# A change to a kernel

A Trainium2 kernel in Tile. Each change is traced through the code before it is run; then its result is given, and at the end why.

## The inputs

From the reference program:

~~~python
D_MODEL = 1024
BATCH = 1
SEQ = 1024
DEPTH = 1
CHUNK = 64
N_META = 16
Q_BLOCK = 128
N_PAD = Q_BLOCK - N_META
PREFIX = N_PAD + N_META
MIX_WIDTH = D_MODEL
RET_HEADS = 4
RET_DV = (MIX_WIDTH // 2) // RET_HEADS
RET_DK = RET_DV // 2
FOX_HEADS = 8
FOX_DH = (MIX_WIDTH // 2) // FOX_HEADS
D_FF = 2816
CONV_W = 3
ROPE_BASE = 10000.0
EPS = 1e-6
NEG = -1e30
RET_QK = RET_HEADS * RET_DK
RET_V = RET_HEADS * RET_DV
FOX_W = FOX_HEADS * FOX_DH
SPLIT_POINTS = (RET_QK, 2 * RET_QK, 2 * RET_QK + RET_V, 2 * RET_QK + 2 * RET_V,
                2 * RET_QK + 2 * RET_V + FOX_W, 2 * RET_QK + 2 * RET_V + 2 * FOX_W,
                2 * RET_QK + 2 * RET_V + 3 * FOX_W)
IN_WIDTH = 2 * RET_QK + 2 * RET_V + 3 * FOX_W + FOX_HEADS
kernel_name = "hymba_retention_fox_convffn_block"
_drawn_inputs = setup_inputs
def setup_inputs(seed: int = 0) -> dict:
    key = jax.random.key(seed)
    ks = jax.random.split(key, 13)
    f32 = jnp.float32
    return {
        "x": jax.random.normal(ks[0], (BATCH, SEQ, D_MODEL), f32),
        "meta_tokens": jax.random.normal(ks[1], (N_META, D_MODEL), f32),
        "attn_norm_g": 1.0 + 0.02 * jax.random.normal(ks[2], (DEPTH, D_MODEL), f32),
        "w_in": jax.random.normal(ks[3], (DEPTH, D_MODEL, IN_WIDTH), f32) * D_MODEL ** -0.5,
        "fox_forget_b": jax.random.uniform(ks[4], (DEPTH, FOX_HEADS), f32, 1.0, 5.0),
        "ret_norm_g": 1.0 + 0.02 * jax.random.normal(ks[5], (DEPTH, RET_V), f32),
        "w_out": jax.random.normal(ks[6], (DEPTH, MIX_WIDTH, D_MODEL), f32) * MIX_WIDTH ** -0.5,
        "ffn_norm_g": 1.0 + 0.02 * jax.random.normal(ks[7], (DEPTH, D_MODEL), f32),
        "w_up": jax.random.normal(ks[8], (DEPTH, D_MODEL, 2 * D_FF), f32) * D_MODEL ** -0.5,
        "conv_w": jax.random.normal(ks[9], (DEPTH, CONV_W, D_FF), f32) * CONV_W ** -0.5,
        "conv_b": 0.02 * jax.random.normal(ks[10], (DEPTH, D_FF), f32),
        "w_down": jax.random.normal(ks[11], (DEPTH, D_FF, D_MODEL), f32) * D_FF ** -0.5,
        "final_norm_g": 1.0 + 0.02 * jax.random.normal(ks[12], (D_MODEL,), f32),
    }
def setup_inputs(seed=0):
    import zlib
    import numpy as np
    out = dict(_drawn_inputs(seed))
    spreads = {}
    factors = {'attn_norm_g': 2.919,
     'ret_norm_g': 6.514,
     'ffn_norm_g': 4.136,
     'conv_b': 6.086,
     'final_norm_g': 2.891}
    for name, (base, spread) in spreads.items():
        noise = np.random.default_rng([zlib.crc32(name.encode()), seed]).standard_normal(out[name].shape)
        drawn = base * np.exp(spread * noise) if base else spread * noise
        out[name] = __import__('jax').numpy.asarray(drawn.astype(out[name].dtype))
    for name, factor in factors.items():
        out[name] = (out[name] * factor).astype(out[name].dtype)
    return out
~~~

## The kernel

This version passes the check below. Parts that the changes do not touch are left out, as marked.

~~~python
from contextlib import ExitStack, nullcontext
import numpy as np
import concourse.bass as bass
import concourse.tile as tile
from concourse import mybir
from concourse.bass import bass_isa
from concourse._compat import with_exitstack
F32 = mybir.dt.float32
F32R = mybir.dt.float32r
AF = mybir.ActivationFunctionType
ALU = mybir.AluOpType
PSUM = bass.MemoryType.PSUM
DRAM = bass.MemoryType.DRAM
P = 128
NM = 16
NF = 1024
NT = NM + NF
Q0 = 14
NQ = NT - Q0
KT = 8
NH_R = 4
NH_F = 8
NFT = 22
EPS = 1e-6
NEG = -1e30
CH_Q = [(0, 342), (342, 342), (684, 342)]
CX_T = [(0, 272), (272, 256), (528, 256), (784, 256)]
CX_Q = [(0, 258), (258, 256), (514, 256), (770, 256)]
TT = [(0, NM)] + [(NM + P * j, P) for j in range(8)]
KTILES = [(P * j, min(P, NT - P * j)) for j in range(9)]
S_AG, S_FG, S_LG, S_RG = 0, 8, 16, 24
S_CW, S_CB, S_FB, S_END = 28, 94, 116, 124
FX = {}
# ... lines 34 to 41 left out
RVW = [520, 512]
CHUNKS = [(14, 242), (256, 256), (512, 256), (768, 272)]
CW = 272
XG = [0, NM + 256, NM+512, NM+768, NT]
XT = [0, 3, 5, 7, 9]
RVE = "dve"
GL = [0, 0, 1, 1]
W1 = [1, 1, 1, 1, 1, 1, 1, 1]
XB = 4
RV = 3
LW = [[max(0, q + n - max(q, P * j)) for j in range(9) if P * j < q + n] for q, n in CHUNKS]
GRP = 2
RA, SR = 3, (6, 7, 9, 10)
NATIVE = (2, 3)
NA = 6
NB_ = 0
RB = 2
AHEAD = 1
ND = CHUNKS[3][0] - Q0
GP = 3
WARM = 9
WAB = 2
W0P = 3
NM_ = 2
SCALE = [[], [], [0, 1], [4, 5]]
SC6 = 1
SCP = 0
FIN = 1
FCH = [(512, 512), (0, 256), (256, 256)]
NP = NFT // 2
SU, SPR = 3, 6
NW = 514
AHEAD_W = 5
HALF = (258, 256)
PROD = ("A11", "S1", "S2", "S3", "S4", "A12", "A22")
TOKS = ("B11", "T1", "T2", "T3", "B22", "B21", "T4")
@with_exitstack
def tile_hymba_block(ctx, tc, xt, xn, wrv0, wrv1, wft, wout, wup, wdn, small, cst, rope, dtab, out):
    nc = tc.nc
    act, dve, pool, pe, sp = nc.scalar, nc.vector, nc.gpsimd, nc.tensor, nc.sync
    def f(t):
        return t.bitcast(F32)
    def mk(es, name, bufs=1, **kw):
        return es.enter_context(tc.tile_pool(name=name, bufs=bufs, reuse_waits="tile", **kw))
    cp = mk(ctx, "const")
    dr = ctx.enter_context(tc.tile_pool(name="dram", bufs=1, space=DRAM))
# ... lines 88 to 92 left out
    mix_d = [dr.tile([P, NQ], F32, name=f"mix{k}") for k in range(KT)]
    def bank(pl):
        n = names[id(pl)]
        return pl.tile([P, 512], F32, tag=n, name=n)
    sm = cp.tile([P, S_END], F32, name="sm")
    idf = cp.tile([P, P], F32, name="idf")
    idr = cp.tile([P, P], F32R, name="idr")
    ones = cp.tile([P, 1], F32, name="ones")
    epsc = cp.tile([P, 1], F32, name="epsc")
    msk = cp.tile([P, P], F32R, name="msk")
    c_d = dr.tile([3, 9 * NH_F * P], F32, name="c_d")
    rts = [cp.tile([P, 9], F32, name=f"rts{i}") for i in range(len(XG) - 1)]
    r9 = cp.tile([P, 9], F32, name="r9")
    rT = cp.tile([9, P], F32, name="rT")
    def split(hi, lo, src, eng_lo):
        act.copy(hi, src)
        eng_lo.tensor_tensor(lo, src, f(hi), op=ALU.subtract)
# ... lines 110 to 112 left out
    def xbuf(ci, name):
        return xp.tile([P, KT * 272 if ci == 0 else 2 * NQ], F32R, tag="x0" if ci == 0 else "xc", name=name,
                       bufs=2 if ci == 0 else 6)
    xc = [[xbuf(ci, f"x{e}{ci}")[:, :KT * (b - a)].rearrange("p (k n) -> p k n", k=KT) for e in "hl"]
          for ci, (a, b) in enumerate(zip(XG, XG[1:]))]
    def X(e, k, a, n):
        ci = max(i for i in range(4) if XG[i] <= a)
        return xc[ci][e][:, k, a - XG[ci]:a - XG[ci] + n]
    wb = ExitStack()
    wf = mk(wb, "wf", 2)
    rb = wf.tile([P, NT], F32, name="rb", bufs=1)
    wge = ExitStack()
    wg = mk(wge, "wg", 2)
    def stage(nm, dt=F32):
        return sp_.tile([P, NT], dt, tag="st", name=nm)
    def load_ft(name, eng_lo, after=None):
        off = FX[name]
        hs, ls = [], []
        for half in range(2):
            raw = wf.tile([P, 512], F32, tag="raw", name="f_raw", bufs=RB)
            with tc.issue_after(after.ins) if after is not None else nullcontext():
                sp.dma_start(raw, wft[:, off + half * 512:off + (half + 1) * 512])
            h = wg.tile([P, 4, P], F32R, tag="fh", name="f_hi")
            l = wg.tile([P, 4, P], F32R, tag="fl", name="f_lo")
# ... lines 137 to 140 left out
    def proj_t(unit, chunks, t0):
        hs, ls = unit
        pss = []
        for a, n in chunks:
            pss.append(bank(pj)[:, :n])
            for k in range(KT):
                w_h, w_l = hs[k // 4][:, k % 4, :], ls[k // 4][:, k % 4, :]
                for i, (w_, e) in enumerate(((w_h, 0), (w_h, 1), (w_l, 0))):
                    pe.matmul(pss[-1], lhsT=w_, rhs=X(e, k, t0 + a, n),
                              start=(k == 0 and i == 0), stop=(k == KT - 1 and i == 2))
            yield pss[-1], (a, n)
    def proj_n(wt, k, ps, t0, c0, w):
        w_h, w_l = wt[k]
        x_h, x_l = X(0, k, t0, P), X(1, k, t0, P)
        pe.matmul(ps[:, :w], lhsT=x_h, rhs=w_h[:, c0:c0 + w], start=(k == 0), stop=False)
        pe.matmul(ps[:, :w], lhsT=x_h, rhs=w_l[:, c0:c0 + w], start=False, stop=False)
        pe.matmul(ps[:, :w], lhsT=x_l, rhs=w_h[:, c0:c0 + w], start=False, stop=(k == KT - 1))
    def load_rv(p, wr, pool_, k):
        w = RVW[p]
        raw = pool_.tile([P, 520], F32, tag="raw", name="rv_raw", bufs=RV)
        sp.dma_start(raw[:, :w], (wrv0, wrv1)[p][:, k * w:(k + 1) * w])
        h = wr.tile([P, 520], F32R, tag="rh", name="rv_hi", bufs=8)
        l = wr.tile([P, 520], F32R, tag="rl", name="rv_lo", bufs=8)
        split(h[:, :w], l[:, :w], raw[:, :w], (dve if RVE == "dve" or (RVE == "mix" and k % 2) else pool) if p == 0 else (dve, pool)[W1[k]])
        return h, l
    def forget_gates(bb, z):
        n = 9 * NH_F
        zf = z.rearrange("p a b -> p (a b)")
        t1, t2, t3, t4 = [bb.tile([P, n], F32, tag=f"fg{i}", name=f"fg{i}") for i in range(4)]
# ... lines 170 to 182 left out
        tri = bb.tile([P, 2 * P], F32, tag="tri", name="tri")
# ... lines 184 to 187 left out
        cs = bb.tile([P, n], F32, tag="fg3", name="cs")
        cp_ = bb.tile([P, n], F32, tag="fg1", name="cp")
# ... lines 190 to 196 left out
        ct = bb.tile([P, 2 * P], F32, tag="tri", name="ct")
        for i in range(3):
            c_ = bb.tile([P, n], F32R, tag="fg0", name="cpc")
# ... lines 200 to 206 left out
    sq_d = [dr.tile([P, NQ], F32, name=f"sq{s}") for s in range(2)]
    def head_sum(h, rs_, sq, c_):
        pool.partition_all_reduce(rs_, sq, P, bass_isa.ReduceOp.add)
        sp.dma_start(ro_d[h][:, c_], rs_[0:1, :])
    def retention(p, wt, ps_first):
        rw = RVW[p] - 256
        ots = [gp.tile([P, NQ], F32, tag="g", name="ot") for _ in range(2)]
        dts = []
        for s in range(2):
            dt = bk.tile([P, 514], F32, tag="dt", name="dt", bufs=2)
            sp.dma_start(dt, dtab[2 * p + s])
            dts.append(dt)
        rss = [bb.tile([P, P], F32, tag="rs", name="rs", bufs=2) for _ in range(2)]
        r2s = [None, None]
        if p == 0:
            z = bk.tile([P, 9, NH_F], F32, tag="z", name="z")
            pool.memset(z, 200.0)
        ev = [0]
        for b in range(4):
# ... lines 226 to 232 left out
            for j in js:
                t0, r = TT[j]
                tb = bk.tile([P, 384], F32, tag="ropet", name="ropet", bufs=3)
                sp.dma_start(tb[:r], rope[p, :r, j * 384:(j + 1) * 384])
                if ps_first is not None and b == 0:
                    ps = ps_first[0][j]
                else:
# ... lines 240 to 242 left out
                y = bk.tile([P, 4, 2, 32], F32, tag="ry", name="ry", bufs=2)
# ... lines 244 to 249 left out
                t1 = bk.tile([P, 4, 2, 32], F32, tag="rt1", name="rt1", bufs=2)
                t2 = bk.tile([P, 4, 2, 32], F32, tag="rt2", name="rt2", bufs=2)
# ... lines 252 to 256 left out
                nq = bk.tile([P, 384], F32R, tag="nq", name="nq", bufs=4)
                nk = bk.tile([P, 4, 64], F32R, tag="nk", name="nk", bufs=5)
# ... lines 259 to 266 left out
            for nm in ("ka", "qa", "ql", "kb", "qb"):
                if nm != "ql":
                    ops[nm] = bk.tile([P, CW], F32R, tag=nm, name=nm, bufs=2)
                def src(j, r):
                    nkf = nks[j].rearrange("p a b -> p (a b)")
                    return {"ka": nkf[:r, 0:P], "kb": nkf[:r, P:256], "qa": nqs[j][:r, 0:P],
                            "qb": nqs[j][:r, P:256], "ql": nqs[j][:r, 256:384]}[nm]
# ... lines 274 to 285 left out
            for j in js:
                t0, r = TT[j]
                if ps_first is not None and b == 0:
                    ps = ps_first[1][j]
                else:
# ... lines 291 to 293 left out
                vn = bk.tile([P, 2, 2, P], F32R, tag="vn", name="vn", bufs=5)
# ... lines 295 to 300 left out
            for s in range(2):
# ... lines 302 to 306 left out
                for (j, q_) in keys:
# ... lines 308 to 313 left out
                    sf = bb.tile([P, 258], F32, tag="sf", name="sf", bufs=2)
                    sh = bb.tile([P, 258], F32R, tag="sh", name="sh", bufs=3)
                    sl = bb.tile([P, 258], F32R, tag="sl", name="sl", bufs=3)
# ... lines 317 to 337 left out
                if b < 3:
# ... lines 339 to 344 left out
                    R = rss[s]
                    tmp = bb.tile([P, P], F32, tag="rtmp", name="rtmp", bufs=1)
# ... lines 347 to 354 left out
                    r2 = bb.tile([P, P], F32R, tag=f"r2{s}", name="r2", bufs=2)
# ... lines 356 to 360 left out
        def fin():
            for s in range(2):
                h = 2 * p + s
                sq = bb.tile([P, NQ], F32, tag="rsq", name="rsq") if p == 0 else stage("rsq")[:, :NQ]
                act.activation(sq, ots[s], AF.Square)
                if p == 1:
                    sqs.append(sq)
                    sp.dma_start(mix_d[h], ots[s])
                else:
                    sp.dma_start(sq_d[s], sq)
            if p == 0:
                forget_gates(bb, z)
# ... lines 373 to 378 left out
    qz = [[bk.tile([P, CW], F32R, name=f"qz{i}{s}") for s in range(2)] for i in range(2)]
# ... lines 380 to 382 left out
    warm = cp.tile([P, 1], F32, name="warm")
# ... lines 384 to 386 left out
    XW = max(b - a for a, b in zip(XG, XG[1:]))
    lx = []
    wt0 = []
    zt = xsp.tile([P, 640], F32R, name="zt")
# ... lines 391 to 400 left out
    def load_x(k, gi):
        c0, c1 = XG[gi], XG[gi + 1]
        n = c1 - c0
        xs = xsp.tile([P, XW], F32, tag="xs", name="xs", bufs=XB)[:, :n]
        lx.append(sp.dma_start(xs, xt[:, k * NT + c0:k * NT + c1]))
        if gi == 0:
            wt0.append(load_rv(0, wr, xsp, k))
        g = sm[:, S_AG + k:S_AG + k + 1]
        act.activation(xc[gi][0][:, k, :], xs, AF.Copy, scale=g)
        dve.scalar_tensor_tensor(xc[gi][1][:, k, :], xs, g, f(xc[gi][0])[:, k, :], op0=ALU.mult, op1=ALU.subtract)
    def rt_cols(gi):
        tiles = TT[XT[gi]:XT[gi + 1]]
        n = len(tiles)
        r_ = rts[gi][:, XT[gi]:XT[gi] + n]
        for i, (t0, r) in enumerate(tiles):
            xr = xsp.tile([P, 1024], F32, tag="xr", name="xr", bufs=2)
            lx.append(sp.dma_start(xr[:r], xn[t0:t0 + r, :]))
            act.activation(xr[:r], xr[:r], AF.Square, accum_out=r_[:r, i:i + 1])
        act.activation(r_, r_, AF.Sqrt, bias=epsc, scale=1.0 / 1024)
        dve.reciprocal(r_, r_)
# ... lines 421 to 439 left out
    ro_d = [dr.tile([1, NQ], F32, name=f"ro{h}") for h in range(4)]
    def norms():
        for i, r in enumerate(rts):
            dve.tensor_copy(r9[:, XT[i]:XT[i + 1]], r[:, XT[i]:XT[i + 1]])
        rb_d = dr.tile([1, NT], F32, name="rb_d")
        ps = bank(pv)
        pe.transpose(ps[:9, :P], r9, idf)
        act.copy(rT, ps[:9, :P])
        sp.dma_start(rb_d[:, 0:NM], rT[0:1, 0:NM])
        sp.dma_start(rb_d[:, NM:].rearrange("o (j p) -> (o j) p", p=P), rT[1:9, :])
        sp.dma_start(rb, rb_d.to_broadcast([P, NT]))
# ... lines 451 to 453 left out
    mixg_d = [dr.tile([P, NQ], F32, name=f"mixg{h}") for h in range(7)]
    def gate(h, gt, o, late=False):
        for ps, (a, n) in proj_t(load_ft(f"rg{h}", (dve, pool)[GL[h]], lx[-1] if h == 0 else None), CX_Q, Q0):
            dve.tensor_tensor(gt[:, a:a + n], ps, rb[:, Q0 + a:Q0 + a + n], op=ALU.mult)
        act.activation(gt, gt, AF.Silu)
        if late:
            sp.dma_start(o, ro_d[h].to_broadcast([P, NQ]))
            dve.tensor_tensor(gt, gt, o, op=ALU.mult)
            sp.dma_start(o, mix_d[h])
        dve.scalar_tensor_tensor(gt, gt, sm[:, S_RG + h:S_RG + h + 1], o, op0=ALU.mult, op1=ALU.mult)
        sp.dma_start(mixg_d[h] if late else mix_d[h], gt)
    EARLY = 6
    units_w = ["fq0", "fk0", "fv0", "fq1", "fk1", "fv1", "rg2", "fq2", "fk2", "fv2", "rg3", "fq3", "fk3", "fv3"] + [f"wo{d}" for d in range(KT)]
    raws, wts, qst, kst = {}, {}, {}, {}
    def w_dma(u):
        if u < len(units_w):
            nm = units_w[u]
            src = wout[int(nm[2])] if nm[:2] == "wo" else wft[:, FX[nm]:FX[nm] + KT * P]
            raws[u] = []
            for hf in range(2):
                n = (NA - 4) * P if nm[:2] == "wo" and int(nm[2]) < EARLY and hf else 512
                raw = wf.tile([P, 512], F32, tag="raw", name="f_raw", bufs=RB)
                sp.dma_start(raw[:, :n], src[:, hf * 512:hf * 512 + n])
                raws[u].append((raw, n // P))
# ... lines 478 to 497 left out
    HS = (slice(0, 64), slice(64, P))
    m7 = []
    k1, kB, q1, qB, qm = [[fp.tile([P, NT], F32R, name=f"{n}{s}") for s in range(2)]
# ... lines 501 to 508 left out
    vaH = [(fq, fp)[i].tile([P, 9, 3, 64], F32R, name=f"vaH{i}") for i in range(2)]
    vaL = [(fq, fp)[i].tile([P, 9, 3, 64], F32R, name=f"vaL{i}") for i in range(2)]
# ... lines 511 to 513 left out
    mxs = [fp.tile([P, 9, 3], F32, name=f"mx{i}") for i in range(2)]
    for t in mxs:
        pool.memset(t, NEG)
    rs_d = [dr.tile([1, NQ], F32, name=f"rs{i}") for i in range(2)]
    md = [dr.tile([2, 9 * P], F32, name=f"md{i}") for i in range(2)]
    def w_split(u, half=None):
        if u < len(units_w):
            if half != 1:
                wts[u] = []
            todo = raws[u] if half is None else raws[u][half:half + 1]
            if half != 0:
                raws.pop(u)
            for raw, n in todo:
                h = wg.tile([P, 4, P], F32R, tag="fh", name="f_hi")
                l = wg.tile([P, 4, P], F32R, tag="fl", name="f_lo")
                split(h[:, :n], l[:, :n], raw.rearrange("p (a b) -> p a b", b=P)[:, :n], dve)
                wts[u].append((h, l))
    def v_tiles(vst, p, g0, g1):
        T = bank(pT)
        for j in range(g0, g1):
            r = KTILES[j][1]
            pe.transpose(T[:r, (j - g0) * P:(j - g0 + 1) * P], vst[:, P * j:P * j + r], idf)
        for a, b, r in ((g0, min(g1, 8), P), (8, g1, NT - 8 * P)):
            if a < b:
                src = T[:r, (a - g0) * P:(b - g0) * P].rearrange("p (j s e) -> p j s e", s=2, e=64)
                hi, lo = vaH[p % 2][:r, a:b, 0::2, :], vaL[p % 2][:r, a:b, 0::2, :]
                act.copy(hi, src)
                dve.tensor_tensor(lo, src, f(hi), op=ALU.subtract)
    def gate_tail(h, gt):
        o = stage("aux")[:, :NQ]
        act.activation(gt, gt, AF.Silu)
        sp.dma_start(o, ro_d[h].to_broadcast([P, NQ]))
        def step1():
            dve.tensor_tensor(gt, gt, o, op=ALU.mult)
            sp.dma_start(o, mix_d[h])
        def step2():
            dve.scalar_tensor_tensor(gt, gt, sm[:, S_RG + h:S_RG + h + 1], o, op0=ALU.mult, op1=ALU.mult)
            sp.dma_start(mixg_d[h], gt)
        return [lambda: None, step1, lambda: None, step2]
    VT = ((0, 2), (2, 4), (4, 6), (6, 9))
    mt = {}
    def dense():
        late, c = [], 0
        def add(*x):
            nonlocal c
            if not late:
                c = 0
            late.extend(x)
        def tick():
            nonlocal c
            c += 1
            if late and c >= late[0][0]:
                late.pop(0)[1]()
                c = 0
        for u, nm in enumerate(units_w):
# ... lines 569 to 574 left out
            if kind in ("fq", "fk"):
                st = fq.tile([P, NT], F32, tag=kind, name=kind)
# ... lines 577 to 613 left out
    def prep_k(h):
        p, s = divmod(h, 2)
        h_, o_ = HS[s], HS[1 - s]
        prep_c(h)
        act.copy(kB[s][h_], kst[p][h_])
        dve.tensor_tensor(k1[s][o_], kst[p][h_], f(kB[s])[h_], op=ALU.subtract)
        dup[0] = sp.dma_start(f(k1[s])[h_], f(kB[s])[h_])
    def prep_c(h):
        s = h % 2
        o = 64 - 64 * s
        cd = c_d.rearrange("i (j h p) -> i j h p", h=NH_F, p=P)
        sp.dma_start(f(kB[s])[o:o + 3, 0:NM], cd[:, 0, h, 0:NM])
        sp.dma_start(f(kB[s])[o:o + 3, NM:].rearrange("i (j p) -> i j p", p=P), cd[:, 1:9, h, :])
    def prep_q(h):
        p, s = divmod(h, 2)
        h_, o_ = HS[s], HS[1 - s]
        c = slice(Q0, NT)
        act.copy(q1[s][h_, c], qst[p][h_, c])
        sp.dma_start(f(qm[s])[h_, c], f(q1[s])[h_, c])
        dve.tensor_tensor(qB[s][h_, c], qst[p][h_, c], f(q1[s])[h_, c], op=ALU.subtract)
        dup[0] = sp.dma_start(f(q1[s])[o_, c], f(q1[s])[h_, c])
    def max_step(h, j):
# ... lines 636 to 639 left out
        for ci, a in enumerate(range(0, w, 512)):
            n = min(512, w - a)
            last = a + n == w
            ps = bank(pS)
            pe.matmul(ps[:R - q_, :n], lhsT=qm[s][:, t0 + q_:t0 + R], rhs=kB[s][:, a:a + n], start=True, stop=not last)
            if last:
                pe.matmul(ps[:R - q_, n - R:n], lhsT=msk[:, q_:R], rhs=idr[:, :R], start=False, stop=True)
            dve.tensor_reduce(mxs[s][:R - q_, j, ci:ci + 1], ps[:R - q_, :n], axis=mybir.AxisListType.X, op=ALU.max)
    def max_end(h):
        s = h % 2
        mf = fp.tile([P, 9], F32, tag="mf", name="mf", bufs=2)
        dve.tensor_reduce(mf, mxs[s], axis=mybir.AxisListType.X, op=ALU.max)
        m2 = fp.tile([P, 2, 9], F32R, tag="m2", name="m2", bufs=2)
        dve.tensor_scalar(m2[:, 0, :], mf, -1.0, None, op0=ALU.mult)
        dve.scalar_tensor_tensor(m2[:, 1, :], mf, -1.0, f(m2)[:, 0, :], op0=ALU.mult, op1=ALU.subtract)
        return m2
    def max_rows(h, m2):
        s = h % 2
        T = bank(pT)
        pe.transpose(T[:18, :P], f(m2).rearrange("p a b -> p (a b)"), idf)
        mr = fp.tile([18, P], F32, tag="mr", name="mr", bufs=1)
        act.copy(mr, T[:18, :P])
        sp.dma_start(md[s].rearrange("i (j p) -> (i j) p", p=P), mr)
        o = 64 - 64 * s + 3
        sp.dma_start(f(qB[s])[o:o + 2, Q0:P], md[s][:, 0:P - Q0])
        dup[0] = sp.dma_start(f(qB[s])[o:o + 2, P:NT], md[s][:, P:NT])
# ... lines 666 to 682 left out
    NU = len(units) // NH_F
    pt, po_ = {}, {}
    def part_s(t):
# ... lines 686 to 688 left out
        pf = fp.tile([P, 512], F32, tag="pf", name="pf", bufs=3)
        P2 = fp.tile([P, 2, 512], F32R, tag="P2", name="P2", bufs=4)
        spans = []
        for (i, q0, n, off) in parts:
            t0, r = KTILES[i]
            diag = q0 < t0 + r
            for e, (k_, q_) in enumerate(((k1, q1), (kB, qB))):
                pe.matmul(ps[:r, off:off + n], lhsT=k_[s][:, t0:t0 + r], rhs=q_[s][:, q0:q0 + n],
                          start=(e == 0), stop=(e == 1 and not diag))
            if diag:
                m = t0 + r - q0
# ... lines 700 to 709 left out
    def part_d(t):
        P2, pf, spans = pt[t]
        for r, a, b in spans:
            dve.tensor_tensor(P2[:r, 1, a:b], pf[:r, a:b], f(P2)[:r, 0, a:b], op=ALU.subtract)
    o_t = {}
    def part_v(t):
# ... lines 716 to 718 left out
        P2 = pt.pop(t)[0]
        last_u = t + 1 == len(units) or units[t + 1][:2] != (h, ci)
        if (h, ci) not in po_:
            po_[h, ci] = bank(pO)
        po = po_[h, ci]
        for x, (i, q0, n, off) in enumerate(parts):
# ... lines 725 to 728 left out
            for e, (v_, P_) in enumerate(((vH, 0), (vH, 1), (vL, 0))):
                pe.matmul(po[:, q0 - qs:qn], lhsT=v_, rhs=P2[:r, P_, off:off + n],
                          start=(i == 0 and e == 0), stop=(fin and e == 2))
        if not last_u:
            return
        h_, o_ = HS[s], HS[1 - s]
        if h not in o_t:
            o_t[h] = fp.tile([P, NQ], F32, tag="o", name="o", bufs=2)
# ... lines 737 to 745 left out
        if ci == 3:
            row = 64 - 64 * s
            sp.dma_start(rs_d[s], o[row:row + 1, :])
            sr = fp.tile([P, 9], F32, tag="sr", name="sr", bufs=2)
            sp.dma_start(sr[:114], rs_d[s].rearrange("o (p c) -> (o p) c", c=9))
            o_t[h] = (o, sr)
    def norm1(h):
        s = h % 2
        o, sr = o_t[h]
        dve.reciprocal(sr[:114], sr[:114])
        sp.dma_start(rs_d[s].rearrange("o (p c) -> (o p) c", c=9), sr[:114])
        rc = stage("rc")[:, :NQ] if wA[0] is None else wA[0].tile([P, NQ], F32, tag="rc", name="rc", bufs=1)
        sp.dma_start(rc[HS[s]], rs_d[s].to_broadcast([64, NQ]))
        o_t[h] = (o, rc)
    def norm2(h):
        p, s = divmod(h, 2)
        h_ = HS[s]
        o, rc = o_t.pop(h)
        dve.tensor_tensor(o[h_], o[h_], rc[h_], op=ALU.mult)
        if p < 3:
            sp.dma_start(mixg_d[4 + p][h_, :], o[h_])
        else:
            act.copy(m7[0][h_], o[h_])
            dve.tensor_tensor(m7[1][h_], o[h_], f(m7[0])[h_], op=ALU.subtract)
    srow = []
    def head_rstds():
        t = fp.tile([P, NQ], F32, tag="o", name="rst", bufs=2)[:114, :36]
        for h in range(4):
            sp.dma_start(t[:, 9 * h:9 * h + 9], ro_d[h].rearrange("o (p c) -> (o p) c", c=9))
        act.activation(t, t, AF.Sqrt, bias=epsc[:114], scale=1.0 / P)
        dve.reciprocal(t, t)
        for h in range(4):
            sp.dma_start(ro_d[h].rearrange("o (p c) -> (o p) c", c=9), t[:, 9 * h:9 * h + 9])
    def scale_rows(k, hf):
        t = stage("srow")
        c_ = slice(hf * NQ // 2, (hf + 1) * NQ // 2)
        raw, rc = t[:, :NQ // 2], t[:, NQ // 2:NQ]
        with tc.issue_after(dup[0].ins):
            sp.dma_start(raw, mix_d[k][:, c_])
        with tc.issue_after(dup[0].ins):
            sp.dma_start(rc, ro_d[k][:, c_].to_broadcast([P, NQ // 2]))
        pool.tensor_tensor(raw, raw, rc, op=ALU.mult)
        return lambda: sp.dma_start(mixg_d[k][:, c_], raw)
    def load_m(k, m):
        raw = f(m)[:, 1, :]
        with tc.issue_after(dup[0].ins):
            sp.dma_start(raw, mixg_d[k])
    def split_m(k):
        m = mt[k]
        split(m[:, 0, :], m[:, 1, :], f(m)[:, 1, :], pool if k < NA else dve)
    hres = [dr.tile([P, NQ], F32, name=f"hres{d}") for d in range(EARLY)]
    hst = {}
    def h_load(d):
        if d < EARLY:
            hst[d] = stage("hst")[:, :NQ] if wA[0] is None else wA[0].tile([P, NQ], F32, tag="hst", name="hst", bufs=3)
            sp.dma_start(hst[d], xt[:, d * NT + Q0:(d + 1) * NT])
    def fill(u0):
        pss = {}
        def part(d, ci, ks, first, stop):
            if first:
                pss[ci] = bank(pj)
            ps, (a, n) = pss[ci], CH_Q[ci]
            for k in ks:
                w_h, w_l = (t[:, k % 4, :] for t in wts[u0 + d][k // 4])
                for i, (w_, hl) in enumerate(((w_h, 0), (w_h, 1), (w_l, 0))):
                    pe.matmul(ps[:, :n], lhsT=w_, rhs=mt[k][:, hl, a:a + n],
                              start=(first and k == ks[0] and i == 0), stop=(stop and k == ks[-1] and i == 2))
                    yield 160
            if stop:
                dve.tensor_tensor(hst[d][:, a:a + n], ps[:, :n], hst[d][:, a:a + n], op=ALU.add)
# ... lines 816 to 838 left out
    ENG = {mybir.EngineType.PE, mybir.EngineType.DVE, mybir.EngineType.Activation, mybir.EngineType.Pool}
    LAG = 3
# ... lines 841 to 843 left out
    def run(upto):
        while done[0] < upto:
            c = next(dn, 0)
            if c == 0:
                done[0] = 1 << 60
            done[0] += c
    U = KT * 9 * 160
    V = U
    F = EARLY * 9 * NA * 160
    END = 11 * U + 3 * U + F + 2400
    g0 = 3 * U + U // 2
    GOAL = [g0 + (END - g0) * h // 8 for h in range(8)] + [1 << 50]
# ... lines 856 to 859 left out
    SPLIT = (4, 4, 5, 5, 6, 7, 8, 8, 9)
    with tc.manual_schedule(engines=ENG):
        for s_ in range(2):
            rs_ = fp.tile([P, NQ], F32, tag="o", name="rss", bufs=2)
            head_sum(2 + s_, rs_, sqs[s_], slice(0, NQ))
        for x in range(6):
            t = f(fp.tile([P, 2, 512], F32R, tag="P2", name="sqp", bufs=4))
# ... lines 867 to 940 left out
    def nbank():
        ring8[0] += 1
        return bank((pj, pj, pj, pq, pq, pq, pv, pv)[(ring8[0] - 1) % 8])
    hr_ = mk(ctx, "hr", 4, side="right")
    def big(g, name, dt=F32):
        return hr_.tile([P, 2 * NW], dt, tag="H" + g, name=name)
    H = [big("ab"[d // 4], f"H{d}") for d in range(KT)]
# ... lines 948 to 950 left out
    def quad(pool_, name):
        return pool_.tile([P, 2, NW], F32R, tag="c", name=name)
    acc2 = stage("acc2")[:, :NQ]
    ORD = (6, 0, 1, 7, 2, 3, 4, 5)
    EB = [d for d in ORD if d < EARLY]
    CK = (KT - NA) * P
# ... lines 957 to 959 left out
    hd = [dr.tile([P, NQ], F32, name=f"hd{d}") for d in range(KT)]
    ud = [dr.tile([P, NF], F32, name=f"ud{i}") for i in range(NFT)]
    sd = [dr.tile([P, 4 * 512], F32, name=f"sd{i}") for i in range(NP)]
    td = [dr.tile([P, 4 * 512], F32, name=f"td{i}") for i in range(NP)]
    def load_w(d):
        raw = wo.tile([P, CK], F32, tag="eraw", name="wo_raw", bufs=2)
        sp.dma_start(raw, wout[d][:, NA * P:])
        wh = wo.tile([P, HALF[0]], F32R, tag="eh", name="wo_h", bufs=4)[:, :CK]
        wl = wo.tile([P, HALF[0]], F32R, tag="el", name="wo_l", bufs=4)[:, :CK]
        split(wh, wl, raw, pool)
        return wh, wl
# ... lines 971 to 983 left out
    def rest_h(d, pss):
        for ps, (a, n) in zip(pss, CH_Q):
            dve.tensor_tensor(H[d][:, a:a + n], ps[:, :n], H[d][:, a:a + n], op=ALU.add)
        for n in range(2):
            act.activation(hss[d][n][:, 0, :], H[d][:, n * NW:(n + 1) * NW], AF.Copy, scale=sm[:, S_FG + d:S_FG + d + 1])
        sp.dma_start(hd[d], H[d][:, :NQ])
    def rest_l(d):
        for n in range(2):
            dve.scalar_tensor_tensor(hss[d][n][:, 1, :], H[d][:, n * NW:(n + 1) * NW], sm[:, S_FG + d:S_FG + d + 1],
                                     f(hss[d][n])[:, 0, :], op0=ALU.mult, op1=ALU.subtract)
    def rest_s(d, di):
        if d == ORD[0]:
            act.activation(acc2, H[d][:, :NQ], AF.Square)
        else:
            sq = (stage("sq3") if di < 3 else fw.tile([P, 2 * NW], F32, tag="fa", name="sq3", bufs=4))[:, :NQ]
            act.activation(sq, H[d][:, :NQ], AF.Square)
            dve.tensor_tensor(acc2, acc2, sq, op=ALU.add)
    ws, tags, occ = {}, {"b": [], "w": []}, []
    def w_tile(ft, name):
        n = len(occ) - 8
        tg = "b" if ft > 3 and n % 2 else "w"
        occ.append(tags[tg][-4] if len(tags[tg]) >= 4 else -9)
        tags[tg].append(n)
        ws[ft, name] = (big("b", name, F32R)[:, :1024].rearrange("p (e n) -> p e n", e=2) if tg == "b"
                        else wu.tile([P, 2, 512], F32R, tag="wp", name=name, bufs=4))
        return ws[ft, name]
    def w_slot(n):
        tg = "b" if n >= 14 and n % 2 else "w"
        return tags[tg][-4] if len(tags[tg]) >= 4 else -9
    def up_w():
        for ft in range(NFT):
            raws_ = []
            for kh in range(2):
                raw = big("a", "u_raw")[:, :1024] if ft + kh > 3 else wu.tile([P, 1024], F32, tag="raw", name="u_raw", bufs=2)
                sp.dma_start(raw, wup[ft, :, kh * 1024:(kh + 1) * 1024])
                raws_.append(raw)
            A11, A21, A12, A22 = (raws_[kh][:, ab * 512:(ab + 1) * 512] for kh, ab in ((0, 0), (0, 1), (1, 0), (1, 1)))
            def put(name, src_):
                t = w_tile(ft, name)
                split(t[:, 0, :], t[:, 1, :], src_, pool)
            if ft < 2:
                for n_, s_ in (("A11", A11), ("A12", A12), ("A21", A21), ("A22", A22)):
                    put(n_, s_)
                    yield
                continue
            if ft == 2:
                pool.tensor_tensor(A21, A21, A22, op=ALU.add)
            put("A11", A11)
            yield
            if ft > 2:
                pool.tensor_tensor(A21, A21, A22, op=ALU.add)
            pool.tensor_tensor(A11, A21, A11, op=ALU.subtract)
# ... lines 1036 to 1050 left out
    def prep(g):
        while len(occ) - 8 < 7 * (NFT - 2) and len(occ) - 8 - g <= AHEAD_W and w_slot(len(occ) - 8) < g:
            next(wgen)
    def wk(w, k):
        return (w[:, e, (k % 4) * P:(k % 4 + 1) * P] for e in range(2))
    def plain_mm(ft, ab, k, ki, pss, chunks):
        w_h, w_l = wk(ws[ft, f"A{ab + 1}{k // 4 + 1}"], k)
        for i, (w_, hl) in enumerate(((w_h, 0), (w_h, 1), (w_l, 0))):
            for ps, (n, a, b) in zip(pss, chunks):
                pe.matmul(ps[:, :b - a], lhsT=w_, rhs=hss[k][n][:, hl, a:b],
                          start=(ki == 0 and i == 0), stop=(ki == KT - 1 and i == 2))
    def prod(w, toks, pss, first=True, last=True):
        for k in range(4):
            w_h, w_l = wk(w, k)
            for i, (w_, hl) in enumerate(((w_h, 0), (w_h, 1), (w_l, 0))):
                for j, ps in enumerate(pss):
                    a = j * HALF[0]
                    pe.matmul(ps[:, :HALF[j]], lhsT=w_, rhs=toks[k][:, hl, a:a + HALF[j]],
                              start=(first and k == 0 and i == 0), stop=(last and k == 3 and i == 2))
    def conv(ft, at, bt):
        cw = [sm[:, S_CW + 22 * i + ft:S_CW + 22 * i + ft + 1] for i in range(3)]
        ca = fw.tile([P, 2 * NW], F32, tag="fa", name="ca", bufs=4)[:, :NF]
        def c0():
            act.activation(ca, at[:, 0:NF], AF.Copy, scale=cw[0])
        def c1():
            dve.scalar_tensor_tensor(ca, at[:, 1:1 + NF], cw[1], ca, op0=ALU.mult, op1=ALU.add)
            dve.scalar_tensor_tensor(ca, at[:, 2:2 + NF], cw[2], ca, op0=ALU.mult, op1=ALU.add)
        def c2():
            act.activation(ca, ca, AF.Silu, bias=sm[:, S_CB + ft:S_CB + ft + 1])
        def c3():
            dve.tensor_tensor(bt, bt, ca, op=ALU.mult)
            sp.dma_start(ud[ft], bt)
        return [c0, c1, c2, lambda: None, c3]
    def down_src(p, i):
        wn, tn = PROD[p], TOKS[p]
        w_ = (wdn[i + NP * (wn[2] == "2")][:, 512 * (wn[1] == "2"):][:, :512] if wn[0] == "A"
              else sd[i][:, (int(wn[1]) - 1) * 512:int(wn[1]) * 512])
        u_ = (ud[i + NP * (tn[1] == "2")][:, 512 * (tn[2] == "2"):][:, :512] if tn[0] == "B"
              else td[i][:, (int(tn[1]) - 1) * 512:int(tn[1]) * 512])
        return w_, u_
    def down_w(n, keep=None):
        raw = big("a", "d_raw")[:, :1024] if n < 2 else eq.tile([P, 1024], F32, tag="draw", name="d_raw", bufs=4)
        for c, x in enumerate(down_src(*divmod(n, NP))):
            sp.dma_start(raw[:, c * 512:c * 512 + 512], x)
        if n == 0:
            hl = [big("b", x, F32R)[:, :1024] for x in ("d_hi", "d_lo")]
        else:
            t_ = (keep or eq).tile([P, 2, 1024], F32R, tag="dk" if keep else "dhl", name="d_hl", bufs=NP - 1 if keep else 3)
            hl = [t_[:, e, :] for e in range(2)]
        split(hl[0], hl[1], raw, dve)
        return hl
    def raw2(i_, src_):
        t_ = wu.tile([P, 1024], F32, tag="raw", name="raw2", bufs=2)
        sp.dma_start(t_, src_)
        return t_[:, :512], t_[:, 512:]
    def w_sums(i):
        (a11, a21), (a12, a22) = raw2(i, wdn[i]), raw2(i, wdn[i + NP])
        def go():
            dve.tensor_tensor(a21, a21, a22, op=ALU.add)
            dve.tensor_tensor(a11, a21, a11, op=ALU.subtract)
            dve.tensor_tensor(a22, a22, a11, op=ALU.subtract)
            dve.tensor_tensor(a12, a12, a11, op=ALU.subtract)
            for c, x in enumerate((a21, a11, a22, a12)):
                sp.dma_start(sd[i][:, c * 512:(c + 1) * 512], x)
        return go
    def u_sums(i, bt):
        b11, b12 = raw2(i, ud[i])
        t_ = wu.tile([P, 1024], F32, tag="raw", name="raw2", bufs=2)
        t1, t2 = t_[:, :512], t_[:, 512:]
        b21, b22 = bt[:, :512], bt[:, 512:]
        def go():
            dve.tensor_tensor(t1, b12, b11, op=ALU.subtract)
            dve.tensor_tensor(t2, b22, t1, op=ALU.subtract)
            dve.tensor_tensor(b12, b22, b12, op=ALU.subtract)
            dve.tensor_tensor(b11, b21, t2, op=ALU.subtract)
            for c, x in enumerate((t1, t2, b12, b11)):
                sp.dma_start(td[i][:, c * 512:(c + 1) * 512], x)
# ... lines 1128 to 1130 left out
    with tc.manual_schedule(engines=ENG):
# ... lines 1132 to 1157 left out
        on = fw.tile([P, P], F32, name="on")
# ... lines 1159 to 1163 left out
        CA = ((0, 0, 258), (0, 258, NW), (1, 0, 512))
        CB = ((0, 2, NW), (1, 0, 512))
        CN = ((0, 512), (512, 1024), (1024, NQ))
        tts = [(P * j, min(P, NQ - P * j)) for j in range(9)]
        fr2 = fw.tile([P, 9], F32, name="fr2")
        dg2 = fw.tile([P, 2 * NW], F32, tag="fa", name="dg2", bufs=4)
# ... lines 1170 to 1178 left out
                    pe.matmul(ps[:r, j:j + 1], lhsT=acc2[:, t0:t0 + r], rhs=ones, start=True, stop=True)
                for r, a, b in ((P, 0, 8), (2, 8, 9)):
                    act.activation(fr2[:r, a:b], ps[:r, a:b], AF.Sqrt, bias=epsc[:r], scale=1.0 / 1024)
                    dve.reciprocal(fr2[:r, a:b], fr2[:r, a:b])
                for j, (t0, r) in enumerate(tts):
                    if j % 3 == 2:
                        act.activation(dg2[:r, t0:t0 + r], idf[:r, :r], AF.Copy, scale=fr2[:r, j:j + 1])
                    else:
                        dve.tensor_scalar(dg2[:r, t0:t0 + r], idf[:r, :r], fr2[:r, j:j + 1], None, op0=ALU.mult)
            if ki == 4:
                prs2 = [bank(pq) for _ in range(3)]
                for j, (t0, r) in enumerate(tts):
                    pe.matmul(prs2[j // 4][:, t0 % 512:t0 % 512 + r], lhsT=on[:r], rhs=dg2[:r, t0:t0 + r], start=True, stop=True)
            plain_mm(0, 1, k, ki, pb, CB)
        ats = [fw.tile([P, 2 * NW], F32, tag="fa", name="at", bufs=4) for _ in range(2)]
        bts = [stage("bt")[:, :NF] for _ in range(2)]
        for ps, (a, b) in zip(pa, ((0, 258), (258, NW), (NW, NQ))):
            act.copy(ats[0][:, a:b], ps[:, :b - a])
        next(wgen)
        next(wgen)
        for c in range(KT):
            for i, (a, b) in enumerate(CN):
                dve.scalar_tensor_tensor(H[c][:, a:b], H[c][:, a:b], sm[:, S_FG + c:S_FG + c + 1], prs2[i][:, :b - a],
                                         op0=ALU.mult, op1=ALU.mult)
        def q_(n, k):
            r, c = divmod(n, 2)
            return H[k + 4 * r][:, c * NW:(c + 1) * NW]
        n_c = [0]
        def toks_of(name, ks=range(4)):
            o, a, b = {"B11": (0, 0, 0), "T1": (0, 1, 0), "T2": (0, 3, 0), "T3": (1, 3, 1), "T4": (0, 2, 0), "B21": (2, 2, 2),
                       "B22": (3, 3, 3)}[name]
            for k in ks:
                if name[0] == "T":
                    dve.tensor_tensor(q_(o, k), q_(a, k), q_(b, k), op=ALU.subtract)
            for k in ks:
                t = quad(hq if n_c[0] < 12 else hp, name)
                n_c[0] += 1
                toks.setdefault(name, []).append(t)
                split(t[:, 0, :], t[:, 1, :], q_(o, k), dve)
        pa = [bank(pj) for _ in range(3)]
        for ki, k in enumerate(ORD):
            plain_mm(1, 0, k, ki, pa, CA)
        toks_of("B11")
        for ps, a in zip(pb, (0, 512)):
            act.copy(bts[0][:, a:a + 512], ps)
        next(wgen)
        next(wgen)
        toks_of("T1")
        toks_of("B22")
        for ps, (a, b) in zip(pa, ((0, 258), (258, NW), (NW, NQ))):
            act.copy(ats[1][:, a:b], ps[:, :b - a])
        for t_, o_ in ((ats[0], 0), (ats[1], 0), (bts[0], 2)):
            for i, (a, b) in enumerate(CN):
                a_ = max(a, o_)
                dve.tensor_tensor(t_[:, a_ - o_:b - o_], t_[:, a_ - o_:b - o_], prs2[i][:, a_ - a:b - a], op=ALU.mult)
        toks_of("B21")
        next(wgen)
        next(wgen)
        pb, pc, pd = [bank(pv) for _ in range(2)], [bank(pj) for _ in range(2)], [bank(pq) for _ in range(2)]
        p1 = [f(wo.tile([P, HALF[0]], F32R, tag="eh", name="p1", bufs=4)) for _ in range(2)]
        prod(ws[1, "A21"], toks["B11"], pb)
        for j in range(2):
            act.copy(p1[j][:, :HALF[j]], pb[j][:, :HALF[j]])
        prod(ws[1, "A21"], toks["T1"], pc, True, False)
        prod(ws[1, "A22"], toks["B22"], pc, False, True)
        prod(ws[1, "A22"], toks["B21"], pd)
        cv0, cv1 = (conv(i, ats[i], bts[i]) for i in range(2))
        cv0[0]()
        for j in range(2):
            m = HALF[j] - 2 * j
            dve.tensor_tensor(bts[1][:, 512 + j * 258:512 + j * 258 + m], pc[j][:, :m], p1[j][:, :m], op=ALU.add)
        next(wgen)
        toks_of("T2")
        for j in range(2):
            dve.tensor_tensor(bts[1][:, j * 256:j * 256 + 256], pd[j][:, 2 - 2 * j:258 - 2 * j], p1[j][:, 2 - 2 * j:258 - 2 * j],
                              op=ALU.add)
        pend = cv0[1:3] + cv0[4:] + cv1
        ring8[0] = 6
        st, wnext, unext, tl = {}, [], [], []
        for ft in range(2, NFT):
            e_ = {n: [f(wo.tile([P, HALF[0]], F32R, tag=tg, name=n, bufs=4)) for _ in range(2)]
                  for n, tg in (("p1", "eh"), ("u2", "eh"), ("v", "el"), ("u3", "el"))}
            at = fw.tile([P, 2 * NW], F32, tag="fa", name="at", bufs=4)
            bt = stage("bt")[:, :NF]
            for s_, (wn, tn) in enumerate(zip(PROD, TOKS)):
                ps = [nbank() for _ in range(2)]
                if s_ < 2:
                    p5 = ps
                prod(ws.pop((ft, wn)), toks[tn], ps)
                prep(7 * (ft - 2) + s_)
                if ft == NFT - 1 and s_ in (4, 5):
                    st[s_ - 4] = down_w(s_ - 4)
                if s_ == 0:
                    for j in range(2):
                        act.copy(e_["p1"][j][:, :HALF[j]], ps[j][:, :HALF[j]])
                if ft == 2 and s_ == 0:
                    toks_of("T3")
                for j in range(2):
                    n = HALF[j]
                    m = n - 2 * j
                    for o, x, y in (
                            [], [],
                            ((e_["u2"][j][:, :n], ps[j][:, :n], e_["p1"][j][:, :n]), (e_["v"][j][:, :m], p5[j][:, :m], e_["u2"][j][:, :m])),
                            ((e_["u3"][j][:, :n], ps[j][:, :n], e_["u2"][j][:, :n]),
                             (bt[:, 512 + j * 258:512 + j * 258 + m], p5[j][:, :m], e_["u3"][j][:, :m])),
                            ((at[:, NW + j * 258:NW + j * 258 + m], ps[j][:, :m], e_["v"][j][:, :m]),),
                            ((at[:, j * 258:j * 258 + n], ps[j][:, :n], e_["p1"][j][:, :n]),),
                            ((bt[:, j * 256:j * 256 + 256], ps[j][:, 2 - 2 * j:258 - 2 * j], e_["u3"][j][:, 2 - 2 * j:258 - 2 * j]),))[s_]:
                        dve.tensor_tensor(o, x, y, op=ALU.add)
                if pend:
                    pend.pop(0)()
                if ft == 2 and s_ in (2, 3):
                    toks_of("T4", (2 * s_ - 4, 2 * s_ - 3))
                end = ft == NFT - 1
                j, r_ = divmod(7 * ft + s_ - 25, 6)
                if r_ == 0 and 0 <= j < NP:
                    wnext.pop(0)()
                if tl and (s_ == 1 or end and s_ == 5):
                    tl.pop()()
                if s_ == (2 if end else 3) and unext:
                    tl.append(u_sums(*unext.pop(0)))
                if r_ == 3 and -1 <= j < NP - 1:
                    wnext.append(w_sums(j + 1))
                if ft == NFT - 1 and s_ == 2:
                    hqs.close()
                    eq = mk(ctx, "eq", 2)
            pend = pend + conv(ft, at, bt)
            pend.pop(0)()
            if ft >= NP:
                unext.append((ft - NP, bt))
        pend.append(u_sums(*unext.pop()))
        for g in pend:
            g()
    fh.close()
    es = mk(ctx, "es", 2, side="right")
    acs, prs, prb, fos, fr, left, late = {}, {}, {}, {}, {}, {}, {}
    def down_mm(ps, hl, n, c0, d, first, stop):
        wh, wl = (x[:, d * P:(d + 1) * P] for x in hl)
        uh, ul = (x[:, 512 + c0:512 + c0 + n] for x in hl)
        pe.matmul(ps, lhsT=wh, rhs=uh, start=first, stop=False)
        pe.matmul(ps, lhsT=wh, rhs=ul, start=False, stop=False)
        pe.matmul(ps, lhsT=wl, rhs=uh, start=False, stop=stop)
    def down_h(ps, c0, n, d):
        hsl = H[d][:, 2 + c0:2 + c0 + n]
        dve.tensor_tensor(hsl, hsl, ps, op=ALU.add)
    def square(ci, d):
        c0, n = FCH[ci]
        hsl = H[d][:, 2 + c0:2 + c0 + n]
        x = ci, d // 4
        if d % 4 == 0:
            acs[x] = es.tile([P, 512], F32, tag="ac", name="ac3", bufs=3)[:, :n]
            act.activation(acs[x], hsl, AF.Square)
        else:
            sq = es.tile([P, 512], F32, tag="sq4", name="sq4", bufs=3)[:, :n]
            act.activation(sq, hsl, AF.Square)
            if ci == 0:
                dve.tensor_tensor(acs[x], acs[x], sq, op=ALU.add)
            elif d < 4:
                pool.tensor_tensor(acs[x], acs[x], sq, op=ALU.add)
            else:
                late[ci, d] = sq
    def late_add(t):
        if divmod(t, 8) in late:
            x = acs[t // 8, 1]
            dve.tensor_tensor(x, x, late.pop(divmod(t, 8)), op=ALU.add)
    def sums(ci):
        m = FCH[ci][1] // P
        parts = [acs[ci, 0], acs[ci, 1]] + [late[x] for x in sorted(late) if x[0] == ci]
        fr[ci] = es.tile([P, 4], F32, tag="fr", name="fr", bufs=3)[:, :m]
        pss = [bank(pj) for _ in range(m if ci == 2 else 1)]
        if ci == 2:
            cols = [ps[:, :1] for ps in pss]
            todo = [(e, j) for e in range(len(parts)) for j in range(m)]
        else:
            cols = [pss[0][:, j:j + 1] for j in range(m)]
            todo = [(e, j) for j in range(m) for e in range(len(parts))]
        for e, j in todo:
            pe.matmul(cols[j], lhsT=parts[e][:, j * P:(j + 1) * P], rhs=ones, start=(e == 0), stop=(e == len(parts) - 1))
        for i, ps in enumerate(pss):
            w_ = m // len(pss)
            act.activation(fr[ci][:, i * w_:(i + 1) * w_], ps[:, :w_], AF.Sqrt, bias=epsc, scale=1.0 / 1024)
    def spread(ci):
        dve.reciprocal(fr[ci], fr[ci])
        n = FCH[ci][1]
        prs[ci] = bank(pv)[:, :n]
        dgs = []
        for j in range(n // P):
            dgs.append(es.tile([P, P], F32, tag="dg", name="dg", bufs=4))
            if ci == 2 and j == 0:
                dve.tensor_scalar(dgs[-1], idf, fr[ci][:, j:j + 1], None, op0=ALU.mult)
            else:
                act.activation(dgs[-1], idf, AF.Copy, scale=fr[ci][:, j:j + 1])
        return dgs
    def spread_mm(ci, dgs):
        for j, dg in enumerate(dgs):
            pe.matmul(prs[ci][:, j * P:(j + 1) * P], lhsT=on2, rhs=dg, start=True, stop=True)
    def fo_tile(ci, d):
        n = FCH[ci][1]
        m = 512 // n
        if (ci, d // m) not in fos:
            fos[ci, d // m] = es.tile([P, m, n], F32, tag=f"fo{n}", name="fo", bufs=3 if n == 512 else 7)
        return fos[ci, d // m][:, d % m, :]
    def fo_store(ci, d):
        c0, n = FCH[ci]
        m = 512 // n
        b = d // m
        left[ci, b] = left.get((ci, b), m) - 1
        if not left[ci, b]:
            sp.dma_start(out[b * m * P:(b + 1) * m * P, c0:c0 + n].rearrange("(a p) n -> p a n", p=P), fos[ci, b])
    def fo_dve(ci, d):
        c0, n = FCH[ci]
        dve.scalar_tensor_tensor(fo_tile(ci, d), H[d][:, 2 + c0:2 + c0 + n], sm[:, S_LG + d:S_LG + d + 1], prs[ci],
                                 op0=ALU.mult, op1=ALU.mult)
        fo_store(ci, d)
    def fo_act(ci, d):
        c0, n = FCH[ci]
        if ci not in prb:
            prb[ci] = es.tile([P, 512], F32, tag="prs", name="prs", bufs=1)[:, :n]
            act.copy(prb[ci], prs[ci])
        act.activation(fo_tile(ci, d), H[d][:, 2 + c0:2 + c0 + n], AF.Copy, scale=sm[:, S_LG + d:S_LG + d + 1])
    def fo_pool(ci, d):
        ot = fo_tile(ci, d)
        pool.tensor_tensor(ot, ot, prb[ci], op=ALU.mult)
        fo_store(ci, d)
    with tc.manual_schedule(engines=ENG):
        on2 = es.tile([P, P], F32, name="on2", bufs=1)
        pool.memset(on2, 1.0)
        H = [big("ab"[d // 4], f"H{d}") for d in range(KT)]
# ... lines 1407 to 1409 left out
        def add(o, x, y):
            dve.tensor_tensor(o, x, y, op=ALU.add)
        def residual(d, c0):
            t_ = es.tile([P, 512], F32, tag="hres", name="hres2", bufs=2)
            sp.dma_start(t_, hd[d][:, 2 + c0:514 + c0])
            o = H[d][:, 2 + c0:514 + c0]
            pool.tensor_tensor(o, o, t_, op=ALU.add)
        last, later = {}, []
        KEEP = {1: (2, 4, 6, 8), 2: (2, 4, 6, 8), 3: (1, 9)}
        for n in range(6 * NP):
# ... lines 1420 to 1439 left out
            if p == 5:
# ... lines 1441 to 1443 left out
                elif i == 5:
                    add(acs[0, 0], acs[0, 0], acs[0, 1])
                    prs[0] = es.tile([P, 512], F32, tag="rb0", name="rb0", bufs=1)
# ... lines 1447 to 1527 left out
        same = (k // 64) == (q // 64)
# ... lines 1529 to 1537 left out
def _pack(inputs):
# ... lines 1539 to 1541 left out
    W = a["w_in"][0]
# ... lines 1543 to 1549 left out
    wu = a["w_up"][0].reshape(2, 4, P, 2, NFT, P).transpose(4, 2, 0, 3, 1, 5).reshape(NFT, P, 2048)
# ... lines 1551 to 1559 left out
def kernel(**inputs):
    import concourse.bacc as _bacc
    from concourse.bass_utils import run_bass_kernel_spmd as _run
    nc = _bacc.Bacc("TRN2", target_bir_lowering=False, num_devices=1)
    arrays = _pack(inputs)
    args = [nc.dram_tensor(n, v.shape, mybir.dt.from_np(v.dtype), kind="ExternalInput").ap() for n, v in arrays.items()]
    o = nc.dram_tensor("out_0_dram", (NF, NF), F32, kind="ExternalOutput").ap()
    with tile.TileContext(nc, schedule_with_timeline_sim=True) as tc:
        tile_hymba_block(tc, *args, o)
    r = _run(nc, [arrays], core_ids=[0])
    got = r.results[0]["out_0_dram"]
    return np.ascontiguousarray(got.T).reshape(1, NF, NF)
~~~

## The check

Each version is built for the chip and then run in the instruction-level simulator with its race detector on. The run must end, and the outputs must be finite and agree with the reference within bounds. A version can fail by a data race, a semaphore race, a deadlock, NaN or inf, wrong values, a read of memory that it has not written, or a refusal by the build. The simulator fills memory that was never written with NaN and refuses most reads of bytes that still belong to an earlier tile. Tile gives a tile its slot at its first write; tiles of one tag take their slots in the order in which the code first writes them, while other ready work may be reordered; a deadlock over slots is found when the kernel is built.

## Change 1, to the kernel above

~~~diff
--- before.py
+++ after.py
@@ -1285,7 +1285,7 @@
                             ((at[:, j * 258:j * 258 + n], ps[j][:, :n], e_["p1"][j][:, :n]),),
                             ((bt[:, j * 256:j * 256 + 256], ps[j][:, 2 - 2 * j:258 - 2 * j], e_["u3"][j][:, 2 - 2 * j:258 - 2 * j]),))[s_]:
                         dve.tensor_tensor(o, x, y, op=ALU.add)
-                if pend:
+                if pend and (ft > 2 or s_ not in (1, 2, 3)):
                     pend.pop(0)()
                 if ft == 2 and s_ in (2, 3):
                     toks_of("T4", (2 * s_ - 4, 2 * s_ - 3))
~~~

### Trace

1. The diff has one hunk. In the `for ft in range(2, NFT)` loop, `pend.pop(0)()` is no longer called at `ft == 2`, `s_` 1, 2 and 3. It alters when the closures of `conv(0)`, `conv(1)` and the following ones are emitted. Buffers touched: `ca`/`at` (tag "fa", bufs=4), `bts`/`bt` (the `stage` tag "st"), `ud[ft]`. No matmul, PSUM bank or index changes.

2. Old pop order. `pend = cv0[1:3] + cv0[4:] + cv1` has 2 + 1 + 5 = 8 entries. At `ft` 2, s_0 runs cv0 c1, s_1 c2, s_2 c3, s_3 cv1 c0, s_4 c1, s_5 c2, s_6 the empty lambda. The pop after the loop runs cv1 c3. `conv(2)` keeps five entries.

3. New pop order. At `ft` 2, s_0 runs cv0 c1, s_4 c2, s_5 c3, s_6 cv1 c0; the trailing pop runs cv1 c1. Eight entries remain. At `ft` 3, s_0 runs cv1 c2, s_1 the lambda, s_2 cv1 c3, s_3 to s_6 conv2 c0, c1, c2, lambda; the trailing pop runs conv2 c3. Five conv3 entries remain. At `ft` 4 these run at s_0 to s_4, and the trailing pop runs conv4 c0. The queue has caught up, as in the old order one trip earlier. Trips 5 to 21 and the final `for g in pend` are unchanged.

4. Are values changed? Each closure holds its own `at`, `bt`, `ca`, and their order inside a conv is kept: c0 writes `ca`, c1 reads `at`, c2 applies Silu, c3 multiplies into `bt` and stores `ud[ft]`. `ud[0]` is stored at `ft` 2 s_5 and `ud[1]` at `ft` 3 s_2. Their readers, `u_sums` and `down_src`, come from `ft` 12 on. Values stay the same.

5. Does tag "fa" (four slots) still fit? First writes run dg2, ats0, ats1, ca0 (`cv0[0]()`), then at2 at `ft` 2 s_4, ca1 at s_6, ca2 at `ft` 3 s_3, at3 at s_4, ca3 at `ft` 4 s_0. at2 can have dg2's slot, whose last reader is the `prs2` matmuls. ca1 has ats0's, last read by cv0 c1 at s_0. ca2 has ca0's, done at cv0 c3. at3 has ats1's, last read by cv1 c1. ca3 has ca1's, done at cv1 c3 at `ft` 3 s_2. Every release precedes its demand, so "fa" does not block.

6. Does tag "st" still fit? `bts[0]` is first written by `act.copy(bts[0][:, a:a + 512], ps)`, `bts[1]` by the adds before the loop. bt2's first write is at `ft` 2 s_3, in the tuple `(bt[:, 512 + j * 258:512 + j * 258 + m], p5[j][:, :m], e_["u3"][j][:, :m])`. That is a DVE add, placed before the pop of the same step.

7. Old order: cv0 c3, with `dve.tensor_tensor(bt, bt, ca, op=ALU.mult)` and `sp.dma_start(ud[ft], bt)`, ran at s_2. It let go of `bts[0]` exactly one step before bt2 asked. The lambda left out of `cv0[1:3] + cv0[4:]` is what puts c3 at s_2 and not at s_3, after the write. New order: c3 runs at s_5. At s_3, `bts[0]` and `bts[1]` are both live, both still to be read by DVE multiplies further down the code.

8. This block is `tc.manual_schedule(engines=ENG)` with DVE in `ENG`, read here as keeping DVE in code order. The s_3 add would stand before the s_5 multiply; the Trainium skill's VectorE queue is strict FIFO. With two "st" slots, the add waits for `bts[0]`, whose release needs an instruction behind it: a cycle. With three slots, the place of `acc2` (last read by `lhsT=acc2[:, t0:t0 + r]`) serves bt2, and nothing blocks.

9. The buffer count of `sp_` stands in lines left out. Printed lines fit two slots: late in the loop, bt(ft) is freed by `tl.pop()()` at s_1 of `ft`+2 and bt(ft+2) is written at s_3, so two live tiles suffice there. They do not prove it.

10. At `ft` 3 s_3, bt3 would need `bts[1]`, freed by cv1 c3 at s_2: in time. `w_sums`, `u_sums`, `prep` and the "eh"/"el" tiles count on `ft` and `s_`, not on `pend`.

11. Weighing: values, "fa" and `ud` order hold. The exposed place is bt2's first write at `ft` 2 s_3, now ahead of the release of `bts[0]`. The old order met that release with one step to spare, which points to a two-slot stage tag. The forecast is a slot deadlock found at the build, with the unseen count as the doubt.

Verdict before the run: it deadlocks (chance of passing: 39 in 100).

### Result

The version deadlocked.

~~~text
DeadlockException: Deadlock detected!
Tile psj_8807 (needed by I-8809, InstMatmult from kernel.py::1068) is waiting for a slot of tag 'psj' (without tag= or offset=, a tile's tag is its name) of pool 'psj' (bufs=3); all of that tag's slots are held by psj_8659, psj_8660, psj_8806.
Tile bt_8608 (needed by I-8759, InstTensorTensor from kernel.py::1287) is waiting for a slot of tag 'st' of pool 'st' (bufs=2); all of that tag's slots are held by bt_8268, bt_8269.
Tile u_raw_9050 (needed by I-9051, InstDMACopy from kernel.py::1018) is waiting for a slot of tag 'Ha' of pool 'hr' (bufs=4); all of that tag's slots are held by H2_7576, H3_7577, u_raw_8798, u_raw_9048.
Tile raw2_8951 (needed by I-8952, InstDMACopy from kernel.py::1104) is waiting for a slot of tag 'raw' of pool 'wu' (bufs=2); all of that tag's slots are held by raw2_8949, u_raw_8796.
If the tiles on a line above must be live at the same time, raise bufs= for their tag or give some of them another tag.
  line 1567, in kernel: with tile.TileContext(nc, schedule_with_timeline_sim=True) as tc:
~~~

## Why change 1 failed

Another version passed the same check. Against the failing version:

~~~diff
--- before.py
+++ after.py
@@ -1285,10 +1285,10 @@
                             ((at[:, j * 258:j * 258 + n], ps[j][:, :n], e_["p1"][j][:, :n]),),
                             ((bt[:, j * 256:j * 256 + 256], ps[j][:, 2 - 2 * j:258 - 2 * j], e_["u3"][j][:, 2 - 2 * j:258 - 2 * j]),))[s_]:
                         dve.tensor_tensor(o, x, y, op=ALU.add)
-                if pend and (ft > 2 or s_ not in (1, 2, 3)):
+                if pend:
                     pend.pop(0)()
-                if ft == 2 and s_ in (2, 3):
-                    toks_of("T4", (2 * s_ - 4, 2 * s_ - 3))
+                if ft == 2 and s_ in (3, 4):
+                    toks_of("T4", (2 * s_ - 6, 2 * s_ - 5))
                 end = ft == NFT - 1
                 j, r_ = divmod(7 * ft + s_ - 25, 6)
                 if r_ == 0 and 0 <= j < NP:
~~~

The build stops on bt2's slot. `stage("bt")` draws from tag 'st' of pool 'st' (bufs=2), and the message names the holders, bt_8268 and bt_8269: the two `bts`.

At `ft` 2, `s_` 3, a DVE add writes `bt[:, 512 + j * 258:512 + j * 258 + m]`, the first write of bt2 (the waiting InstTensorTensor I-8759). `bts[0]` is released only after conv 0's `dve.tensor_tensor(bt, bt, ca, op=ALU.mult)` and its store. With pops suppressed at `s_` 1, 2, 3, that closure runs at `s_` 5, behind the add on the same manually ordered engine: a cycle.

The psj line follows. From `ring8[0] = 6`, `s_` 1 takes two pj banks as `p5`, which the blocked add must read. The third pj bank serves `s_` 2, then the first bank of `s_` 5 (likely psj_8806), so psj_8807 finds none. The u_raw and raw2 lines are likely knock-on waits.

Restoring `if pend:` cures it: c3 pops at `s_` 2, one step before the add. The passing original had that same protection. Moving T4 to `s_` 3 and 4 is a separate reorder that still precedes T4's use at `s_` 6. The deciding rule, that a tile takes its slot at its first write, comes from the check's text; the count of two comes from the message.

On a chip. The build stops while the instructions are being ordered, so no program exists and nothing reaches a chip.

The trace in hindsight. Steps 6 to 8 decided it: bt2's first write at `s_` 3 of `ft` 2 stands ahead of `bts[0]`'s release at `s_` 5. Recounted, the pop orders of steps 2 and 3, the "fa" order of step 5 and the two-live-tile count of step 9 all hold. Step 9 rested on a left-out line, the buffer count of the stage pool; the message settles it as bufs=2 and so removes the three-slot branch of step 8. The message does not test step 5: the DVE stops at `s_` 3, ahead of the loop's first "fa" write (at2's, at `s_` 4), so the absence of "fa" from the waits shows nothing. The trace did not follow the held `p5` banks to the psj wait, a consequence and not the cause.

To carry over. When deferred closures are delayed in a manually ordered block, find the one that last reads each rotating tile, and check that it still stands before the first write of the tile that needs its slot.
